# A change to a kernel

A Trainium2 kernel in Tile. Each change is traced through the code before it is run; then its result is given, and at the end why.

## The inputs

From the reference program:

~~~python
D_MODEL = 1024
BATCH = 1
SEQ = 512
DEPTH = 2
N_EVEN = (DEPTH + 1) // 2
N_ODD = DEPTH // 2
EPS = 1e-6
NEG_INF = -1e30
Q_BLOCK = 128
FOX_WIDTH = D_MODEL // 2
FOX_HEAD_DIM = 64
FOX_HEADS = FOX_WIDTH // FOX_HEAD_DIM
SC_WIDTH = D_MODEL - FOX_WIDTH
SC_GROUPS = SC_WIDTH // 64
SC_K = 3
AB_IN = 3 * FOX_WIDTH + FOX_HEADS + 3 * SC_WIDTH
LRU_WIDTH = D_MODEL
LRU_BW = 256
LRU_BLOCKS = LRU_WIDTH // LRU_BW
RG_CONV_K = 4
RG_C = 8.0
RG_MIN_RAD = 0.9
RG_MAX_RAD = 0.999
MEM_LEN = 256
MEM_HEADS = 4
MEM_HEAD_DIM = D_MODEL // MEM_HEADS
D_FF = ((8 * D_MODEL // 3 + 255) // 256) * 256
kernel_name = "fox_shortconv_rglru_sandwich_hybrid"
_drawn_inputs = setup_inputs
def setup_inputs(seed: int = 0) -> dict:
    key = jax.random.key(seed)
    ks = iter(jax.random.split(key, 40))
    dense = lambda shape, fan_in: jax.random.normal(next(ks), shape, jnp.float32) * (fan_in ** -0.5)
    gain = lambda shape: 1.0 + 0.02 * jax.random.normal(next(ks), shape, jnp.float32)
    small = lambda shape: 0.01 * jax.random.normal(next(ks), shape, jnp.float32)
    x = jax.random.normal(next(ks), (BATCH, SEQ, D_MODEL), jnp.float32)
    mem = jax.random.normal(next(ks), (BATCH, MEM_LEN, D_MODEL), jnp.float32)
    rad = jax.random.uniform(next(ks), (N_ODD, LRU_WIDTH), jnp.float32, RG_MIN_RAD, RG_MAX_RAD)
    c_lam = -jnp.log(jnp.expm1(-jnp.log(rad) / RG_C))
    return {
        "x": x,
        "mem": mem,
        "g_mix_pre": gain((DEPTH, D_MODEL)),
        "g_mix_post": gain((DEPTH, D_MODEL)),
        "g_cross_pre": gain((DEPTH, D_MODEL)),
        "g_mem": gain((DEPTH, D_MODEL)),
        "g_cross_post": gain((DEPTH, D_MODEL)),
        "g_ffn_pre": gain((DEPTH, D_MODEL)),
        "g_ffn_post": gain((DEPTH, D_MODEL)),
        "w_xq": dense((DEPTH, D_MODEL, D_MODEL), D_MODEL),
        "w_xkv": dense((DEPTH, D_MODEL, 2 * D_MODEL), D_MODEL),
        "w_xo": dense((DEPTH, D_MODEL, D_MODEL), D_MODEL),
        "w_ffn_gu": dense((DEPTH, D_MODEL, 2 * D_FF), D_MODEL),
        "w_ffn_down": dense((DEPTH, D_FF, D_MODEL), D_FF),
        "ab_w_in": dense((N_EVEN, D_MODEL, AB_IN), D_MODEL),
        "ab_b_f": jax.random.uniform(next(ks), (N_EVEN, FOX_HEADS), jnp.float32, 2.0, 5.0),
        "ab_conv_w": dense((N_EVEN, SC_K, SC_WIDTH), SC_K),
        "ab_w_out": dense((N_EVEN, D_MODEL, D_MODEL), D_MODEL),
        "c_w_in": dense((N_ODD, D_MODEL, 2 * LRU_WIDTH), D_MODEL),
        "c_conv_w": dense((N_ODD, RG_CONV_K, LRU_WIDTH), RG_CONV_K),
        "c_conv_b": small((N_ODD, LRU_WIDTH)),
        "c_w_a": dense((N_ODD, LRU_BLOCKS, LRU_BW, LRU_BW), LRU_BW),
        "c_b_a": small((N_ODD, LRU_BLOCKS, LRU_BW)),
        "c_w_i": dense((N_ODD, LRU_BLOCKS, LRU_BW, LRU_BW), LRU_BW),
        "c_b_i": small((N_ODD, LRU_BLOCKS, LRU_BW)),
        "c_lam": c_lam,
        "c_w_out": dense((N_ODD, LRU_WIDTH, D_MODEL), LRU_WIDTH),
    }
def setup_inputs(seed=0):
    import zlib
    import numpy as np
    out = dict(_drawn_inputs(seed))
    spreads = {}
    factors = {'g_mix_post': 2.845,
     'g_cross_pre': 3.239,
     'g_cross_post': 2.915,
     'g_ffn_pre': 2.957,
     'g_ffn_post': 4.167,
     'c_conv_b': 3.391,
     'c_b_a': 49.107,
     'c_b_i': 24.685}
    for name, (base, spread) in spreads.items():
        noise = np.random.default_rng([zlib.crc32(name.encode()), seed]).standard_normal(out[name].shape)
        drawn = base * np.exp(spread * noise) if base else spread * noise
        out[name] = __import__('jax').numpy.asarray(drawn.astype(out[name].dtype))
    for name, factor in factors.items():
        out[name] = (out[name] * factor).astype(out[name].dtype)
    return out
~~~

## The kernel

This version passes the check below. Parts that the changes do not touch are left out, as marked.

~~~python
from contextlib import ExitStack, nullcontext
import concourse.bass as bass
import concourse.tile as tile
from concourse import mybir
from concourse.masks import make_identity
from concourse._compat import with_exitstack
F32 = mybir.dt.float32
F32R = mybir.dt.float32r
BF16 = mybir.dt.bfloat16
AF = mybir.ActivationFunctionType
ALU = mybir.AluOpType
PE = mybir.EngineType.PE
P = 128
SEQ = 512
D = 1024
KT = D // P
NT = SEQ // P
MEM = 256
# ... lines 19 to 21 left out
TAIL = 8
# ... lines 23 to 26 left out
GB = 6
WS = 4
# ... lines 29 to 37 left out
def trunk_kernel(ctx: ExitStack, tc: tile.TileContext, a: dict, out: bass.AP):
# ... lines 39 to 43 left out
    wst = ctx.enter_context(tc.tile_pool(name="wst", bufs=WS))
    wlo = ctx.enter_context(tc.tile_pool(name="wlo", bufs=WLO))
    whi = ctx.enter_context(tc.tile_pool(name="whi", bufs=WHI))
    gains = ctx.enter_context(tc.tile_pool(name="gains", bufs=GB))
    sp = ctx.enter_context(tc.tile_pool(name="sp", bufs=SB))
    tiny = ctx.enter_context(tc.tile_pool(name="tiny", bufs=20))
    psA = ctx.enter_context(tc.tile_pool(name="psA", bufs=4, space=bass.MemoryType.PSUM))
    psB = ctx.enter_context(tc.tile_pool(name="psB", bufs=4, space=bass.MemoryType.PSUM))
    dram = ctx.enter_context(tc.tile_pool(name="dram", bufs=1, space=bass.MemoryType.DRAM))
    def bankA():
        return psA.tile([P, 512], F32, tag="A", name="bA")
    def bankB():
        return psB.tile([P, 512], F32, tag="B", name="bB")
    def group(name):
        return gpool.tile([P, 4, 512], F32R, tag="g", name=name)
    def sbuf(name, n=512):
        return sp.tile([P, 516], F32, tag="s", name=name)[:, :n]
    def f(ap):
        return ap.bitcast(F32)
# ... lines 63 to 81 left out
    def load_gain(ap, engine=nc.scalar):
        gs = []
        for hf in range(2):
            g = gains.tile([P, 512], F32, tag="gain", name="gain")
            engine.dma_start(out=g, in_=ap[hf * 512:(hf + 1) * 512].partition_broadcast(P))
            gs.append(g)
        return gs
    def split_w(st, nk, c):
        hi = whi.tile([P, nk, c], F32R, tag="wh", name="wh")
        lo = wlo.tile([P, nk, c], F32R, tag="wl", name="wl")
        split_out(st, hi, lo)
        return hi, lo
    def load_raw(w, k0, nk, c0, c):
        st = wst.tile([P, nk, c], F32, tag="st", name="st")
# ... lines 96 to 101 left out
    def load_rows(w, k0, n, c0):
        lo, hi = group("rl"), group("rh")
        for j in range(0, n, 2):
            js = slice(j, j + 2)
            split_out(load_raw(w, k0 + j, 2, c0, 512), hi[:, js, :], lo[:, js, :])
        return hi, lo
    copies, adds = [], []
    loads = [-1 << 30]
    pool = [None]
    def pace(load):
        loads[0] += 1
        if loads[0] > 0 and loads[0] % (COPIES + 1) and copies:
            with tc.issue_after(load.ins):
                copies.pop(0)()
    def spend(n, behind=None):
        if behind is not None:
            pool[0] = nc.gpsimd.tensor_copy(out=stats("at")[:, 0:1], in_=behind).ins
        for _ in range(min(n, len(adds))):
            with tc.issue_after(pool[0]):
                pool[0] = adds.pop(0)().ins
    vectors = (
        ("rcw", a["c_conv_w"][0].rearrange("j (m p) -> (j m) p", p=P)),
        ("rcb", a["c_conv_b"][0].rearrange("(m p) -> m p", p=P)),
        ("rba", a["c_b_a"][0].rearrange("n (m p) -> (n m) p", p=P)),
        ("rbi", a["c_b_i"][0].rearrange("n (m p) -> (n m) p", p=P)),
        ("lam", a["c_lam"][0].rearrange("(m p) -> m p", p=P)),
# ... lines 128 to 133 stand in the diff
        off[name] = off.get("end", 0)
        off["end"] = off[name] + ap.shape[0]
    bf = const.tile([8, 1], F32, name="bf")
    chan = const.tile([P, P], F32, name="chan")
    def ch(name, i, n=1):
        return chan[:, off[name] + i:off[name] + i + n]
    def log1p(e, w, s):
        nc.vector.tensor_scalar_add(out=w, in0=e, scalar1=2.0)
        nc.vector.reciprocal(out=w, in_=w)
        nc.vector.tensor_tensor(out=s, in0=e, in1=w, op=ALU.mult)
        nc.vector.tensor_tensor(out=w, in0=s, in1=s, op=ALU.mult)
# ... lines 145 to 156 left out
    def setup_chan():
        nc.scalar.dma_start(out=bf, in_=a["ab_b_f"].rearrange("o h -> h o"))
        rows = sbuf("rows", P)
# ... lines 160 to 165 left out
        t0, t1, t2 = (sbuf(n, 8) for n in ("lt0", "lt1", "lt2"))
# ... lines 167 to 190 left out
        return tiny.tile([P, 8], F32, tag="st", name=name)
    def row_stats(xt, both=False):
        st = stats("pre")
        for hf in range(2):
            src = xt[:, hf * 512:(hf + 1) * 512]
            if both and hf:
                nc.vector.tensor_tensor_reduce(
                    out=sbuf("sq"), in0=src, in1=src, scale=1.0, scalar=0.0, op0=ALU.mult, op1=ALU.add,
                    accum_out=st[:, hf:hf + 1],
                )
            else:
                sumsq(src, st[:, hf:hf + 1])
        return rstd(st)
    def scaled(xt, g, r):
        hs = []
# ... lines 206 to 215 left out
    class Feat:
        def __init__(self, hi, lo):
            self.hi, self.lo = hi, lo
    def new_hT():
        hi = [group("hTh") for _ in range(2)]
        lo = [group("hTl") for _ in range(2)]
        ft = Feat([hi[k // 4][:, k % 4, :] for k in range(KT)], [lo[k // 4][:, k % 4, :] for k in range(KT)])
        ft.ghi, ft.glo, ft.raw = hi, lo, None
        return ft
# ... lines 225 to 235 left out
    def half_T(hT, k, half):
        if hT.hi:
            cols = slice(half * 256, half * 256 + 256)
# ... lines 239 to 241 left out
    def put_T(hT, t, hs, bank=bankB):
        for hf in range(2):
            ps = bank()
            for j in range(4):
                nc.tensor.transpose(
                    out=ps[:, j * P:(j + 1) * P], in_=hs[hf][:, j * P:(j + 1) * P], identity=ident
                )
            v = ps.rearrange("p (k c) -> p k c", k=4)
            sl = slice(t * P, (t + 1) * P)
            if hT.raw:
                nc.scalar.copy(out=hT.raw[hf][:, :, sl], in_=v)
            hi, lo = dst_T(hT, hf, t)
            last = (
                nc.scalar.copy(out=hi, in_=v).ins,
# ... lines 256 to 262 stand in the diff
                c = 2 * kk + t
                src = hss[t][j // 2][:, (j % 2 * 2 + kk) * P:(j % 2 * 2 + kk + 1) * P]
# ... lines 265 to 274 stand in the diff
        nc.tensor.matmul(out=ps, lhsT=wl, rhs=xh, start=False, stop=last)
    def w_chunk(w, c0):
        return [load_w(w, 4 * kh, 4, c0, 256) for kh in range(2)]
    def ws_steps(w, c0, hT, then):
        ws = w_chunk(w, c0)
        banks = [bankA() for _ in range(2)]
        for kh in range(2):
            wh, wl = ws[kh]
            for m, ps in enumerate(banks):
                for kk in range(4):
                    k = 4 * kh + kk
                    ms = slice(m * P, (m + 1) * P)
# ... lines 287 to 289 left out
    def ws_gemm(w, c0, hT):
        got = []
        for _ in ws_steps(w, c0, hT, got.extend):
            pass
        return got
    def weave(main, side):
        need, done = 0, 0
        alive = True
        def advance():
            nonlocal need, done, alive
            done = 0
            try:
                need = next(side)
# ... lines 303 to 315 left out
    def ws_gemm_split(wss, hT, hook):
        banks = [[bankA() for _ in range(2)] for _ in wss]
        for half in range(2):
            cols = slice(half * 256, half * 256 + 256)
            for i, ws in enumerate(wss):
                for m in range(2):
                    for kh in range(2):
                        wh, wl = ws[kh]
# ... lines 324 to 331 left out
    class Winograd:
        def __init__(self, hT):
            self.hT = hT
        def sums(self):
            r0, r1 = self.hT.raw
            e, l = slice(0, 256), slice(256, 512)
            a21, a11, a22, a12 = r0[:, :, e], r0[:, :, l], r1[:, :, e], r1[:, :, l]
            sub = lambda o, i0, i1: lambda: nc.vector.tensor_tensor(out=o, in0=i0, in1=i1, op=ALU.subtract)
            steps = {"n1": sub(a22, a21, a22), "n3": sub(a21, a21, a11),
# ... lines 341 to 360 left out
        def prepare(self, r):
# ... lines 362 to 364 left out
            tt = wst.tile([P, 4, 256], F32, tag="st", name="tt")
# ... lines 366 to 369 left out
                return (whi.tile([P, 4, n], F32R, tag="wh", name="wh"),
                        wlo.tile([P, 4, n], F32R, tag="wl", name="wl"))
            w1, w2, w3, w4 = parts_g(), parts_w(P), parts_w(256), parts_g()
            raws = {1: (r0, w1), 2: (t2, w2), 3: (tt, w3), 4: (r1, w4)}
            add = lambda o, i0, i1: lambda: nc.vector.tensor_tensor(out=o, in0=i0, in1=i1, op=ALU.add)
# ... lines 375 to 438 left out
    def split_out(src, hi, lo, scale=None):
        if scale is None:
            nc.scalar.copy(out=hi, in_=src)
            nc.vector.tensor_tensor(out=lo, in0=src, in1=f(hi), op=ALU.subtract)
        else:
            nc.scalar.mul(out=hi, in_=src, mul=scale)
            nc.vector.scalar_tensor_tensor(
                out=lo, in0=src, scalar=scale, in1=f(hi), op0=ALU.mult, op1=ALU.subtract
            )
    class OutProj:
        def __init__(self, w, y, nk, g_post, g_pre, hT, first=bankA, second=bankB, final=False):
            self.w, self.y, self.nk = w, y, nk
            self.gains = g_post, g_pre
            self.hT, self.final = hT, final
            self.first, self.second = first, second
            self.banks = None
            self.tails = {}
            self.gate = None
            self.hs = [None] * NT
# ... lines 458 to 464 left out
        def half0_steps(self, ks, first, last):
            if first:
                with tc.issue_after(self.gate) if self.gate else nullcontext():
                    self.g_post = load_gain(self.gains[0])
                self.banks = [self.first() for _ in range(NT)]
            for k in ks:
                wt = load_w(self.w, k, 2, 0, 512)
                for kk in range(2):
                    for t in range(NT):
                        self.mm(self.banks[t], t, wt, kk, k + kk, first and k == ks[0] and kk == 0,
                                last and k == ks[-1] and kk == 1)
                        yield 1
            if last:
                self.st = [stats("post") for _ in range(NT)]
                self.yA = []
                for t in range(NT):
                    sumsq(self.banks[t], self.st[t][:, 0:1])
                    ya = sbuf("ya")
                    nc.vector.tensor_tensor(out=ya, in0=self.banks[t], in1=self.g_post[0], op=ALU.mult)
                    self.yA.append(ya)
        def half0(self, ks, first, last):
            for _ in self.half0_steps(ks, first, last):
                pass
        def load_tail(self, k):
            self.tails[k] = load_rows(self.w, k, min(4, self.nk - k), 512)
        def half1(self, extra=()):
# ... lines 491 to 527 left out
        def next(self, t, after=()):
            with ExitStack() as order:
                for ins in after:
                    order.enter_context(tc.issue_after(ins))
                self.hs[t] = prenorm(x[t], self.g_pre)
        def transpose(self, t, bank=bankB):
            return put_T(self.hT, t, self.hs[t], bank)
# ... lines 535 to 539 left out
    class DownProj(OutProj):
        NJ = NFF // 2
        NG = (NFF + 3) // 4
        ORDER = (("a11", "b11"), ("a22", "t4"), ("n3", "t3"), ("s2", "t2"), ("n1", "t1"), ("a12", "b21"), ("n4", "b22"))
        RAW = {"b11": (0, 0), "b12": (0, 1), "b21": (1, 0), "b22": (1, 1)}
        A = {"a21": 0, "n3": 0, "a11": 1, "n1": 1, "a22": 2, "s2": 2, "n4": 2, "a12": 3}
        SUMS = {"n3": ("a21", "a11"), "s2": ("a22", "n3"), "n1": ("a11", "s2"), "n4": ("a12", "s2")}
        GROUPS = 0, 1, 2, 4, 3, 5
        KEPT = 4
        def __init__(self, layer, g_post, g_pre, hT, final):
            super().__init__(a["w_ffn_down"][layer], None, NFF, g_post, g_pre, hT, final=final)
            self.sums = {n: dram.tile([self.NJ * P, 512], F32, name=f"{n}_{layer}") for n in ("t1", "t2", "t3", "t4")}
            self.y = dram.tile([P, self.NG, 4, 2, 256], F32, name=f"y_{layer}")
            self.raw, self.parts, self.st, self.wt, self.stg = {}, {}, {}, {}, {}
            self.items = [(pr, i) for pr in self.ORDER for i in self.GROUPS]
            self.follow = self.follow_w = None
            self.hs_ = {}
        def rows(self, name, j0, j1):
            if name in self.RAW:
                t, c = self.RAW[name]
                return self.w.rearrange("(j t p) n -> t p j n", t=2, p=P)[t][:, j0:j1, c * 512:c * 512 + 512]
            return self.sums[name].rearrange("(j p) n -> p j n", p=P)[:, j0:j1, :]
        def plan(self):
            for js in ((0, 2), (2, 4), (4, 6), (6, 8), (8, self.NJ)):
                for to, frm, add in (("t3", "b12", "b22"), ("t2", "b11", "t3"), ("t4", "b21", "t2"), ("t1", "b11", "b12")):
                    copies.append(lambda to=to, frm=frm, js=js: nc.sync.dma_start(
                        out=self.rows(to, *js), in_=self.rows(frm, *js)))
                    adds.append(lambda to=to, add=add, js=js: nc.gpsimd.dma_start(
                        out=self.rows(to, *js), in_=self.rows(add, *js), accum_op=ALU.add))
# ... lines 569 to 577 left out
                v = self.stg[jp] = wst.tile([P, 2, 2, 256], F32, tag="st", name="yr")
# ... lines 579 to 592 left out
        def operand(self, name, i):
            return self.raw[i][:, self.A[name], 0:self.width(i)]
        def sub(self, o, n):
            x_, y_ = self.SUMS[o]
            i = self.GROUPS[n]
            nc.vector.tensor_tensor(
                out=self.operand(o, i), in0=self.operand(x_, i), in1=self.operand(y_, i), op=ALU.subtract)
# ... lines 600 to 616 left out
            self.st[s] = wst.tile([P, j1 - j0, 512], F32, tag="st", name="st")
# ... lines 618 to 629 left out
                self.wt[s] = [pool.tile([P, n, 512], F32R, tag=tag, name=tag) for pool, tag in ((whi, "wh"), (wlo, "wl"))]
# ... lines 631 to 641 left out
            hi = whi.tile([P, 4, 256], F32R, tag="wh", name="wh")
            lo = wlo.tile([P, 4, 256], F32R, tag="wl", name="wl")
# ... lines 644 to 662 left out
        def square(self, t, hf, src):
            if t not in self.sq:
                self.sq[t] = stats("post")
            sumsq(src, self.sq[t][:, hf:hf + 1])
        def gain(self, hf, c, to=None):
            nc.vector.tensor_tensor(out=c if to is None else to, in0=c, in1=self.g_post[hf], op=ALU.mult)
        def root(self, t):
            self.r[t] = rstd(self.sq[t])
        def add(self, t, c):
            r = self.r[t]
            for hf in range(2):
                xs = x[t][:, hf * 512:(hf + 1) * 512]
                nc.vector.scalar_tensor_tensor(out=xs, in0=c[hf], scalar=r, in1=xs, op0=ALU.mult, op1=ALU.add)
                if self.final:
                    engine = nc.sync if t > 1 else nc.gpsimd
                    engine.dma_start(out=out[0, t * P:(t + 1) * P, hf * 512:(hf + 1) * 512], in_=xs)
# ... lines 679 to 684 left out
        def scale_raw(self, t):
            self.hs[t] = [sbuf("h") for _ in range(2)]
            for hf, h in enumerate(self.hs[t]):
                nc.scalar.mul(out=h, in_=x[t][:, hf * 512:(hf + 1) * 512], mul=self.r[t])
        def run(self):
            N, M, KEPT = self.NG, len(self.items), self.KEPT
# ... lines 691 to 751 left out
            late = range(M - KEPT, M)
# ... lines 753 to 782 left out
            self.add(3, (p1[1], yb[1]))
            if more:
                self.square_x(3)
                self.scale(2)
                self.root(3)
        def pairs(self, *js):
            for j in js:
                put_T_pair(self.hT, self.hs, j, "gp")
        def hook(self, m):
            if m == 2:
                self.transpose(2)
# ... lines 794 to 799 stand in the diff
        for t in range(2):
            st = stats("mem")
# ... lines 802 to 811 left out
    def memory_T(layer, bank):
        raw = f(group("mTr")).rearrange("p a (b c) -> p (a b) c", c=MEM)
        ghi, glo = group("mTh"), group("mTl")
        vhi = ghi.rearrange("p a (b c) -> p (a b) c", c=MEM)
        vlo = glo.rearrange("p a (b c) -> p (a b) c", c=MEM)
# ... lines 817 to 820 left out
        def turn(t):
            for hf in range(2):
# ... lines 823 to 827 left out
                nc.scalar.copy(out=raw[:, hf * 4:hf * 4 + 4, t * P:(t + 1) * P], in_=ps.rearrange("p (k c) -> p k c", k=4))
        def parts(ks):
            for k in ks:
                g = ch("gm", 8 * layer + k)
                nc.scalar.mul(out=vhi[:, k, :], in_=raw[:, k, :], mul=g)
                nc.vector.scalar_tensor_tensor(
                    out=vlo[:, k, :], in0=raw[:, k, :], scalar=g, in1=f(vhi[:, k, :]), op0=ALU.mult, op1=ALU.subtract
                )
        def last():
            turn(1)
            nc.gpsimd.dma_start(out=memT, in_=raw)
            parts(range(KT))
# ... lines 840 to 852 stand in the diff
                for k in range(KT):
                    wh, wl = ws[k // 4]
# ... lines 855 to 861 stand in the diff
            for k2 in range(0, KT, 2):
                wh, wl = load_w(w, k2, 2, D + nh * 512, 512)
                for kk in range(2):
                    k = k2 + kk
                    for j in range(2):
                        ts = slice(j * P, (j + 1) * P)
                        nc.tensor.matmul(out=banks[j], lhsT=vhi[:, k, ts], rhs=wh[:, kk, :], start=k == 0, stop=False)
                        nc.tensor.matmul(out=banks[j], lhsT=vhi[:, k, ts], rhs=wl[:, kk, :], start=False, stop=False)
# ... lines 870 to 875 stand in the diff
        wq = a["w_xq"][layer]
        scale = -1.0 / 16.0
        o = Feat([None] * KT, [None] * KT)
        qs, ps_, pts = {}, {}, {}
        def q_head(h):
            banks = ws_gemm(wq, h * 256, hT)
            q = group("q")
            for m in range(2):
                split_out(banks[m], q[:, m, :], q[:, 2 + m, :], scale)
            qs[h] = q
            spend(3, f(q)[:, 3, 511:512])
        def scores(h):
            q = qs[h]
            pt = f(group("p")).rearrange("p a (b c) -> p (a b) c", c=MEM)
            for i2 in range(2):
                ps = bankB().rearrange("p (i c) -> p i c", c=MEM)
                for i in range(2):
                    ts = slice((2 * i2 + i) * P, (2 * i2 + i + 1) * P)
# ... lines 894 to 922 left out
        def av(h):
            og = group("o")
            for m in range(2):
                ps = bankB()
                c0 = h * 256 + m * P
                for j in range(2):
                    cs = slice(c0 % 512, c0 % 512 + P)
# ... lines 930 to 945 left out
        proj.y = o
# ... lines 947 to 958 left out
        def act(jp, s, ub):
            ym = proj.y_rows(jp)
            for m in range(2):
                nc.vector.tensor_tensor(out=ym[m], in0=pair(s[m]), in1=pair(ub[m]), op=ALU.mult)
            proj.put_y(jp)
# ... lines 964 to 1001 left out
    def fox(proj):
        w = a["ab_w_in"][0]
        H = 8
        hT = new_hT()
        vg = [group("v") for _ in range(2)]
        vhl = [vg[t // 2].rearrange("p a b -> p (a b)")[:, (t % 2) * 1024:(t % 2) * 1024 + 1024] for t in range(NT)]
        banks = [bankA() for _ in range(NT)]
# ... lines 1009 to 1030 left out
        with tc.manual_schedule(engines={PE, mybir.EngineType.Activation, mybir.EngineType.DVE}):
            load_x(0)
            nc.sync.dma_start(out=grow[0:1], in_=a["g_mix_pre"][0:1, 0:512])
            g1 = gains.tile([P, 512], F32, tag="gain", name="gain")
# ... lines 1035 to 1040 left out
            def whi_v(k0):
                hi = whi.tile([P, 2, 512], F32R, tag="wh", name="wh")
                lo = wlo.tile([P, 2, 512], F32R, tag="wl", name="wl")
# ... lines 1044 to 1054 left out
            hs = scaled(x[0], g, r)
# ... lines 1056 to 1063 left out
            hs = scaled(x[1], g, r)
# ... lines 1065 to 1072 left out
            hs = scaled(x[2], g, r)
# ... lines 1074 to 1079 left out
            hs = scaled(x[3], g, r)
# ... lines 1081 to 1090 left out
        st = load_raw(w, 0, KT, 3 * FOXW, 32)
        wf = whi.tile([P, KT, 64], F32R, tag="wh", name="wf")
# ... lines 1093 to 1097 left out
        z, e, t1, t2 = (sbuf(n)[0:H] for n in ("z", "e", "t1", "t2"))
        proj.gate = nc.scalar.copy(out=e, in_=ps[32:32 + H]).ins
# ... lines 1100 to 1104 left out
        log1p(e, t1, t2)
        nc.vector.scalar_tensor_tensor(
            out=z, in0=z, scalar=0.0, in1=e, op0=ALU.min, op1=ALU.subtract
        )
        nc.vector.memset(t1, 1.0)
        nc.vector.tensor_tensor_scan(
            out=e, data0=t1, data1=z, initial=0.0, op0=ALU.mult, op1=ALU.add
# ... lines 1112 to 1136 stand in the diff
            g = qk[m]
            cb, ag = [], []
            for s in range(2):
                c = sbuf("cb")
                nc.gpsimd.dma_start(out=c, in_=cum[2 * m + s].partition_broadcast(P))
                cb.append(c)
                ag.append(group("pT"))
            pg, p1, gb = f(group("p")), sbuf("p1"), group("pT2")
            pt = [(pg[:, 2 * s, 384:512], p1[:, 256 * s:256 * s + 256], pg[:, 2 * s, 0:384], pg[:, 2 * s + 1, :])
                  for s in range(2)]
            for i in range(NT):
                n1 = (i + 1) * P
                n = max(256, n1)
                bk = [bankB(), bankB()]
                ts = slice(i * P, (i + 1) * P)
# ... lines 1152 to 1172 left out
            lo = [(ag[s][:, 2, :], ag[s][:, 3, :], gb[:, s, 256:512]) for s in range(2)]
            for s in range(2):
                for o, js in enumerate(((0,), (1, 3), (2,))):
                    ps = bankB()
                    n = 0
                    for j in js:
                        for i in range(j, NT):
                            nc.tensor.transpose(
                                out=ps[:, n:n + P], in_=pt[s][i][:, j * P:(j + 1) * P], identity=ident
                            )
                            n += P
# ... lines 1184 to 1190 stand in the diff
                    o, c = TO[j]
                    n = SEQ - j * P
                    lhs = vhl[j][:, (2 * m + s) * P:(2 * m + s + 1) * P]
                    for q, src in enumerate((hi[s][o], lo[s][o])):
                        nc.tensor.matmul(out=ps[:, j * P:], lhsT=lhs, rhs=src[:, c:c + n],
                                         start=j == 0 and q == 0, stop=j == NT - 1 and q == 1)
                own, other = slice(64 * s, 64 * s + 64), slice(64 - 64 * s, 128 - 64 * s)
# ... lines 1198 to 1205 stand in the diff
            def put_c(banks):
# ... lines 1207 to 1218 stand in the diff
                        out=c, in0=t[:, 1:513], scalar=cw[1], in1=c, op0=ALU.mult, op1=ALU.add
                    )
                    nc.vector.scalar_tensor_tensor(
                        out=c, in0=t[:, 0:512], scalar=cw[0], in1=c, op0=ALU.mult, op1=ALU.add
# ... lines 1223 to 1232 stand in the diff
        def main():
# ... lines 1234 to 1244 stand in the diff
                while ("qk", m) not in done:
                    yield 1
# ... lines 1247 to 1258 stand in the diff
                c = 2 * n + m
                t = sbuf("ur", 515)
                nc.gpsimd.memset(t[:, 0:3], 0.0)
                nc.scalar.copy(out=t[:, 3:515], in_=banks[m])
                u = f(PU[n][:, m, :])
                cw = [ch("rcw", 8 * j + c) for j in range(4)]
                nc.vector.tensor_scalar(out=u, in0=t[:, 3:515], scalar1=cw[3], scalar2=ch("rcb", c),
                                        op0=ALU.mult, op1=ALU.add)
                for j in (2, 1, 0):
                    nc.vector.scalar_tensor_tensor(out=u, in0=t[:, j:j + 512], scalar=cw[j], in1=u,
                                                   op0=ALU.mult, op1=ALU.add)
                split_out(u, U[n][:, m, :], U[n][:, 2 + m, :])
        def gates(n):
            st = wst.tile([P, 4, 256], F32, tag="st", name="st")
            for i, nm in enumerate(("c_w_a", "c_w_i")):
                pace(nc.sync.dma_start(out=st[:, 2 * i:2 * i + 2, :], in_=a[nm][0, n].rearrange("(k p) d -> p k d", p=P)))
            wh, wl = split_w(st, 4, 256)
            Q[n] = group("q")
            banks = {}
            for i in range(2):
                for m in range(2):
                    ps = bankB()
                    for k in range(2):
                        ms = slice(m * P, (m + 1) * P)
                        mm3(ps, wh[:, 2 * i + k, ms], wl[:, 2 * i + k, ms], U[n][:, k, :], U[n][:, 2 + k, :],
# ... lines 1284 to 1289 stand in the diff
                nc.scalar.activation(out=tl, in_=banks[0, m], func=AF.Tanh, scale=0.5, bias=hba[:, c:c + 1])
                nc.scalar.activation(out=bx, in_=banks[1, m], func=AF.Tanh, scale=0.5, bias=hba[:, 8 + c:9 + c])
                nc.scalar.activation(out=al, in_=tl, func=AF.Exp, scale=lamh[:, c:c + 1], bias=lamh[:, c:c + 1])
                nc.scalar.activation(out=tl, in_=tl, func=AF.Tanh, scale=lamh[:, c:c + 1], bias=lamh[:, c:c + 1])
                nc.vector.scalar_tensor_tensor(out=bx, in0=bx, scalar=1.0, in1=u, op0=ALU.add, op1=ALU.mult)
                nc.vector.tensor_tensor(out=u, in0=al, in1=al, op=ALU.mult)
                nc.vector.scalar_tensor_tensor(out=tl, in0=u, scalar=1.0, in1=tl, op0=ALU.add, op1=ALU.mult)
            nc.scalar.activation(out=Qf[:, 0:2, :], in_=Qf[:, 0:2, :], func=AF.Sqrt, scale=-0.25)
            for m in range(2):
                al, tl, bx = Pf[:, 2 + m, :], Qf[:, m, :], Qf[:, 2 + m, :]
# ... lines 1300 to 1306 stand in the diff
                s = sbuf("ge")
                nc.scalar.activation(out=s, in_=gp, func=AF.Square)
                nc.vector.tensor_scalar(out=s, in0=s, scalar1=0.044715, scalar2=1.0, op0=ALU.mult, op1=ALU.add)
# ... lines 1310 to 1318 stand in the diff
        conv(1, b1)
        conv(2, ws_gemm(w, D + 512, hT))
        gates(0)
        conv(3, ws_gemm(w, D + 768, hT))
        gates(1)
        gelu(0, ws_gemm(w, 0, hT))
        gates(2)
# ... lines 1326 to 1355 stand in the diff
        hT = new_hT() if layer == 0 else None
        pf.hT = hT
        ffn(layer, hTf, pc, pf)
        prev = pf
_INS = ['x', 'mem', 'g_mix_pre', 'g_mix_post', 'g_cross_pre', 'g_mem', 'g_cross_post', 'g_ffn_pre', 'g_ffn_post', 'w_xq', 'w_xkv', 'w_xo', 'w_ffn_gu', 'w_ffn_down', 'ab_w_in', 'ab_b_f', 'ab_conv_w', 'ab_w_out', 'c_w_in', 'c_conv_w', 'c_conv_b', 'c_w_a', 'c_b_a', 'c_w_i', 'c_b_i', 'c_lam', 'c_w_out']
def kernel(**inputs):
    import numpy as _np
    import concourse.bacc as _bacc
    from concourse.bass_utils import run_bass_kernel_spmd as _run
# ... lines 1365 to 1377 left out
~~~

## The check

Each version is built for the chip and then run in the instruction-level simulator with its race detector on. The run must end, and the outputs must be finite and agree with the reference within bounds. A version can fail by a data race, a semaphore race, a deadlock, NaN or inf, wrong values, a read of memory that it has not written, or a refusal by the build. The simulator fills memory that was never written with NaN and refuses most reads of bytes that still belong to an earlier tile. Tile gives a tile its slot at its first write; tiles of one tag take their slots in the order in which the code first writes them, while other ready work may be reordered; a deadlock over slots is found when the kernel is built.

## Change 1, to the kernel above

~~~diff
--- before.py
+++ after.py
@@ -128,6 +128,7 @@
         ("scw", a["ab_conv_w"][0].rearrange("j (m p) -> (j m) p", p=P)),
         ("gm", a["g_mem"].rearrange("l (m p) -> (l m) p", p=P)),
         ("gp", a["g_mix_pre"][1].rearrange("(m p) -> m p", p=P)),
+        ("gc", a["g_cross_pre"].rearrange("l (m p) -> (l m) p", p=P)),
     )
     off = {}
     for name, ap in vectors:
@@ -256,7 +257,7 @@
                 nc.vector.tensor_tensor(out=lo, in0=v, in1=f(hi), op=ALU.subtract).ins,
             )
         return last
-    def put_T_pair(hT, hss, j, gain):
+    def put_T_pair(hT, hss, j, gain, i0=0, cols=slice(0, 256)):
         ps = bankB()
         for kk in range(2):
             for t in range(2):
@@ -265,10 +266,10 @@
                 nc.tensor.transpose(out=ps[:, c * P:(c + 1) * P], in_=src, identity=ident)
         ks = [(2 * j + kk, ps[:, kk * 256:kk * 256 + 256]) for kk in range(2)]
         for k, v in ks:
-            nc.scalar.mul(out=hT.hi[k][:, 0:256], in_=v, mul=ch(gain, k))
+            nc.scalar.mul(out=hT.hi[k][:, cols], in_=v, mul=ch(gain, i0 + k))
         for k, v in ks:
-            nc.vector.scalar_tensor_tensor(out=hT.lo[k][:, 0:256], in0=v, scalar=ch(gain, k), in1=f(hT.hi[k][:, 0:256]),
-                                           op0=ALU.mult, op1=ALU.subtract)
+            nc.vector.scalar_tensor_tensor(out=hT.lo[k][:, cols], in0=v, scalar=ch(gain, i0 + k),
+                                           in1=f(hT.hi[k][:, cols]), op0=ALU.mult, op1=ALU.subtract)
     def mm3(ps, wh, wl, xh, xl, first, last):
         nc.tensor.matmul(out=ps, lhsT=wh, rhs=xh, start=first, stop=False)
         nc.tensor.matmul(out=ps, lhsT=wh, rhs=xl, start=False, stop=False)
@@ -794,6 +795,155 @@
                 self.scale(3)
             elif m == 3:
                 self.transpose(3)
+    class MixProj(DownProj):
+        PIECES = tuple((n, j) for n in ("a11", "n3") for j in range(2)) + tuple(
+            (n, j) for j in range(2) for n in ("a22", "a12")) + tuple((n, j) for n in ("s2", "n1", "n4") for j in range(2))
+        B = {"a11": "b11", "n3": "t3", "a22": "t4", "a12": "b21", "s2": "t2", "n1": "t1", "n4": "b22"}
+        PLACE = {"a21": (0, 0), "n3": (0, 0), "a11": (0, 1), "n1": (0, 1), "a22": (1, 0), "s2": (1, 0),
+                 "a12": (1, 1), "n4": (1, 1)}
+        SUMS = {"n3": ("a21", "a11"), "s2": ("a22", "n3"), "n1": ("a11", "s2"), "n4": ("a12", "s2")}
+        def __init__(self, layer, w, one, banks):
+            OutProj.__init__(self, w, None, KT, a["g_mix_post"][layer], None, None)
+            self.layer, self.tile0, self.bank_of = layer, (one, 4 - one), banks
+            self.sums = {n: dram.tile([4 * P, 512], F32, name=f"m{n}_{layer}") for n in ("t1", "t2", "t3", "t4")}
+            self.raws, self.parts, self.wt, self.bk, self.sq, self.r = {}, {}, {}, {}, {}, {}
+        def rows(self, name, j0, j1):
+            if name in self.RAW:
+                t, c = self.RAW[name]
+                k = self.tile0[t]
+                return self.w.rearrange("(k p) n -> p k n", p=P)[:, k + j0:k + j1, c * 512:c * 512 + 512]
+            return self.sums[name].rearrange("(j p) n -> p j n", p=P)[:, j0:j1, :]
+        def plan(self):
+            for to, frm, add in (("t3", "b12", "b22"), ("t2", "b11", "t3"), ("t4", "b21", "t2"), ("t1", "b11", "b12")):
+                for js in ((0, 2), (2, 4)):
+                    copies.append(lambda to=to, frm=frm, js=js: nc.sync.dma_start(
+                        out=self.rows(to, *js), in_=self.rows(frm, *js)))
+                    adds.append(lambda to=to, add=add, js=js: nc.gpsimd.dma_start(
+                        out=self.rows(to, *js), in_=self.rows(add, *js), accum_op=ALU.add))
+        def act(self, half, i):
+            if half not in self.raws:
+                self.raws[half] = f(group("yr"))
+            return self.raws[half][:, i, :]
+        def operand(self, name, js):
+            h, e = self.PLACE[name]
+            return self.raws[h][:, js, e * 256:e * 256 + 256]
+        def sub(self, o, js=slice(0, 4)):
+            x_, y_ = self.SUMS[o]
+            nc.vector.tensor_tensor(out=self.operand(o, js), in0=self.operand(x_, js), in1=self.operand(y_, js), op=ALU.subtract)
+        def split(self, name, js=slice(0, 4)):
+            if name not in self.parts:
+                g = group("yp")
+                self.parts[name] = g[:, :, 0:256], g[:, :, 256:512]
+            split_out(self.operand(name, js), *(p[:, js, :] for p in self.parts[name]))
+        def first_pair(self, j):
+            js = slice(2 * j, 2 * j + 2)
+            self.sub("n3", js)
+            self.split("a11", js)
+            self.split("n3", js)
+        def split2(self, i):
+            if "a22" not in self.parts:
+                hi, lo = group("yh"), group("yl")
+                for name, e in (("a22", 0), ("a12", 1)):
+                    self.parts[name] = hi[:, :, e * 256:e * 256 + 256], lo[:, :, e * 256:e * 256 + 256]
+                self.second = hi, lo
+            split_out(self.raws[1][:, i, :], *(g[:, i, :] for g in self.second))
+        def need(self, s):
+            for i in range(len(self.wt), min(s + 1, len(self.PIECES))):
+                name, j = self.PIECES[i]
+                st = wst.tile([P, 2, 512], F32, tag="st", name="st")
+                pace(nc.sync.dma_start(out=st, in_=self.rows(self.B[name], 2 * j, 2 * j + 2)))
+                self.wt[i] = split_w(st, 2, 512)
+        def piece(self, s):
+            name, j = self.PIECES[s]
+            self.need(s + 2)
+            if j == 0:
+                self.bk[name] = [self.bank_of[name]() for _ in range(2)]
+            wh, wl = self.wt[s]
+            hi, lo = self.parts[name]
+            for kk in range(2):
+                k = 2 * j + kk
+                for t in range(2):
+                    ts = slice(t * P, t * P + P)
+                    bk = self.bk[name][t]
+                    nc.tensor.matmul(out=bk, lhsT=hi[:, k, ts], rhs=wh[:, kk, :], start=k == 0, stop=False)
+                    nc.tensor.matmul(out=bk, lhsT=hi[:, k, ts], rhs=wl[:, kk, :], start=False, stop=False)
+                    nc.tensor.matmul(out=bk, lhsT=lo[:, k, ts], rhs=wh[:, kk, :], start=False, stop=k == 3)
+                    yield 1
+        def run(self, *ss):
+            for s in ss:
+                for _ in self.piece(s):
+                    pass
+        def keep(self, name):
+            g = f(group("c_" + name))
+            one, two = ([g[:, 2 * h + t, :] for t in range(2)] for h in range(2))
+            if name == "a11":
+                with tc.issue_after(self.gate) if self.gate else nullcontext():
+                    self.g_post = load_gain(self.gains[0])
+                self.p1, self.q = one, two
+            else:
+                self.v, self.c21 = one, two
+            for t in range(2):
+                nc.scalar.copy(out=one[t], in_=self.bk[name][t])
+        def finish(self, turns, ahead):
+            tt = lambda o, i0, i1, op: nc.vector.tensor_tensor(out=o, in0=i0, in1=i1, op=op)
+            bk, two = self.bk, range(2)
+            self.run(8, 9)
+            for o in ("n1", "n4"):
+                self.sub(o)
+                self.split(o)
+            turns[0]()
+            self.need(12)
+            for t in two:
+                tt(self.q[t], bk["s2"][t], self.p1[t], ALU.subtract)
+            self.run(10, 11)
+            for t in two:
+                tt(self.v[t], self.v[t], self.q[t], ALU.add)
+                tt(self.c21[t], bk["a22"][t], self.v[t], ALU.subtract)
+                self.square(t, 0, self.c21[t])
+            for t in two:
+                tt(self.p1[t], bk["a12"][t], self.p1[t], ALU.add)
+                self.square(2 + t, 0, self.p1[t])
+            turns[1]()
+            ws = ahead()
+            for t in two:
+                tt(self.q[t], bk["n1"][t], self.q[t], ALU.add)
+                tt(self.v[t], bk["n1"][t], self.v[t], ALU.add)
+                self.square(t, 1, self.v[t])
+            self.run(12, 13)
+            return ws
+        def tail(self, c):
+            two = range(2)
+            if c == 0:
+                for t in two:
+                    nc.vector.tensor_tensor(out=self.q[t], in0=self.bk["n4"][t], in1=self.q[t], op=ALU.add)
+                    self.square(2 + t, 1, self.q[t])
+                for t in two:
+                    self.gain(0, self.c21[t])
+                    self.gain(1, self.v[t])
+                    self.root(t)
+                    self.add(t, (self.c21[t], self.v[t]))
+            elif c == 1:
+                for t in two:
+                    self.next_raw(t)
+                for t in two:
+                    self.gain(0, self.p1[t])
+                    self.gain(1, self.q[t])
+            elif c == 2:
+                for t in (2, 3):
+                    self.root(t)
+                    self.add(t, (self.p1[t - 2], self.q[t - 2]))
+                self.pairs(0)
+            elif c == 3:
+                for t in (2, 3):
+                    self.next_raw(t)
+            else:
+                self.pairs(1)
+        def next_raw(self, t):
+            self.r[t] = row_stats(x[t])
+            self.scale_raw(t)
+        def pairs(self, h):
+            for j in range(4):
+                put_T_pair(self.hT, self.hs[2 * h:2 * h + 2], j, "gc", 8 * self.layer, slice(h * 256, h * 256 + 256))
     memT = dram.tile([P, KT, MEM], F32, name="memT")
     def memory_rows():
         mg = group("mem")
@@ -840,13 +990,12 @@
         if layer:
             return vhi, vlo, (lambda: parts(range(4)), lambda: parts(range(4, KT)))
         return vhi, vlo, (lambda: turn(0), last)
-    def memory_kv(layer, vhi, vlo, between):
+    def memory_kv(layer, vhi, vlo, ws, between):
         w = a["w_xkv"][layer]
         kh_, kl_ = group("kh"), group("kl")
         kh = kh_.rearrange("p a (b c) -> p (a b) c", c=MEM)
         kl = kl_.rearrange("p a (b c) -> p (a b) c", c=MEM)
         for c in range(4):
-            ws = w_chunk(w, c * 256)
             ps = bankA()
             for m in range(2):
                 ms = slice(m * P, (m + 1) * P)
@@ -855,7 +1004,9 @@
                     mm3(ps[:, m * MEM:(m + 1) * MEM], wh[:, k % 4, ms], wl[:, k % 4, ms],
                         vhi[:, k, :], vlo[:, k, :], k == 0, k == KT - 1)
             split_out(ps, kh_[:, c, :], kl_[:, c, :])
-        between()
+            if c < 3:
+                ws = w_chunk(w, (c + 1) * 256)
+            between(c)
         vh, vl = group("vh"), group("vl")
         for nh in range(2):
             banks = [bankA() for _ in range(2)]
@@ -870,6 +1021,8 @@
                         nc.tensor.matmul(out=banks[j], lhsT=vlo[:, k, ts], rhs=wh[:, kk, :], start=False, stop=k == KT - 1)
             for j in range(2):
                 split_out(banks[j], vh[:, 2 * j + nh, :], vl[:, 2 * j + nh, :])
+            if nh == 0:
+                between(4)
         return kh, kl, vh, vl
     def cross(layer, hT, kv, proj, hTf):
         kh, kl, vh, vl = kv
@@ -1112,25 +1265,22 @@
         )
         cum = dram.tile([H, SEQ], F32, name="cum")
         nc.gpsimd.dma_start(out=cum, in_=e)
-        y = Feat([None] * KT, [None] * KT)
-        yg, qk, cs = {}, {}, {}
+        qk, cs = {}, {}
         done = set()
         TO = [(0, 0), (1, 0), (2, 0), (1, 384)]
-        def y_group(m):
-            if m not in yg:
-                yg[m] = group("y")
-                y.hi[m], y.lo[m] = yg[m][:, 0, :], yg[m][:, 1, :]
-                y.hi[4 + m], y.lo[4 + m] = yg[m][:, 2, :], yg[m][:, 3, :]
-            return yg[m]
         def qk_pairs(m0):
             def put_q(banks):
                 for i in range(2):
                     qk[m0 + i] = group("qk")
                     split_out(banks[i], qk[m0 + i][:, 0, :], qk[m0 + i][:, 1, :], -0.125)
+                if m0:
+                    spend(1, f(qk[m0])[:, 0, 0:1])
             def put_k(banks):
                 for i in range(2):
                     split_out(banks[i], qk[m0 + i][:, 2, :], qk[m0 + i][:, 3, :])
                     done.add(("qk", m0 + i))
+                if m0:
+                    spend(2, f(qk[m0])[:, 2, 0:1])
             yield from ws_steps(w, m0 * P, hT, put_q)
             yield from ws_steps(w, FOXW + m0 * P, hT, put_k)
         def attention(m):
@@ -1184,7 +1334,7 @@
                     split_out(ps[:, 0:n], hi[s][o], lo[s][o])
                     yield 2
             yield 2
-            yt, tmp = sbuf("yt"), sbuf("tmp")
+            yt, tmp = proj.act(1, m), sbuf("tmp")
             for s in range(2):
                 ps = bankB()
                 for j in range(NT):
@@ -1198,8 +1348,6 @@
                 nc.scalar.copy(out=tmp[own], in_=ps[other])
                 nc.vector.tensor_tensor(out=yt[own], in0=ps[own], in1=tmp[own], op=ALU.add)
                 yield 1
-            gy = y_group(m)
-            split_out(yt, gy[:, 0, :], gy[:, 1, :])
             done.add(("y", m))
         def conv(m0):
             base = 3 * FOXW + H + m0 * P
@@ -1207,12 +1355,16 @@
                 for i in range(2):
                     cs[m0 + i] = sbuf("cs")
                     nc.scalar.copy(out=cs[m0 + i], in_=banks[i])
+                if m0:
+                    spend(2, cs[m0][:, 0:1])
             def put_u(banks):
                 for i in range(2):
                     c = cs[m0 + i]
                     t = sbuf("cu", 514)
                     nc.gpsimd.memset(t[:, 0:2], 0.0)
                     nc.vector.tensor_tensor(out=t[:, 2:514], in0=banks[i], in1=c, op=ALU.mult)
+                    if m0 and i:
+                        spend(3, t[:, 2:3])
                     cw = [ch("scw", 4 * j + m0 + i) for j in range(3)]
                     nc.vector.tensor_scalar_mul(out=c, in0=t[:, 2:514], scalar1=cw[2])
                     nc.vector.scalar_tensor_tensor(
@@ -1223,10 +1375,8 @@
                     )
             def put_b(banks):
                 for i in range(2):
-                    c = cs[m0 + i]
-                    nc.vector.tensor_tensor(out=c, in0=c, in1=banks[i], op=ALU.mult)
-                    gy = y_group(m0 + i)
-                    split_out(c, gy[:, 2, :], gy[:, 3, :])
+                    nc.vector.tensor_tensor(out=proj.act(0, m0 + i), in0=cs[m0 + i], in1=banks[i], op=ALU.mult)
+                proj.first_pair(m0 // 2)
             yield from ws_steps(w, base + FOXW, hT, put_c)
             yield from ws_steps(w, base + 2 * FOXW, hT, put_u)
             yield from ws_steps(w, base, hT, put_b)
@@ -1234,11 +1384,24 @@
             yield from conv(0)
             yield from qk_pairs(2)
             yield from conv(2)
-            yield from proj.half0_steps((4, 6), True, False)
+            yield from proj.piece(0)
+            yield from proj.piece(1)
+            proj.keep("a11")
+            yield from proj.piece(2)
+            yield from proj.piece(3)
+            proj.keep("n3")
             yield lambda: ("y", 1) in done
-            yield from proj.half0_steps((0,), False, False)
+            for m in range(2):
+                proj.split2(m)
+            yield from proj.piece(4)
+            yield from proj.piece(5)
             yield lambda: ("y", 3) in done
-            yield from proj.half0_steps((2,), False, True)
+            for m in range(2, 4):
+                proj.split2(m)
+            proj.sub("s2")
+            proj.split("s2")
+            yield from proj.piece(6)
+            yield from proj.piece(7)
         def side():
             yield 6
             for m in range(4):
@@ -1247,12 +1410,10 @@
                 yield from attention(m)
         for _ in qk_pairs(0):
             pass
-        proj.y = y
         weave(main(), side())
     def rglru(hT, prev, proj):
         w = a["c_w_in"][0]
         U, PU, Q = {}, {}, {}
-        y = Feat([None] * KT, [None] * KT)
         def conv(n, banks):
             U[n], PU[n] = group("u"), group("pu")
             for m in range(2):
@@ -1284,6 +1445,8 @@
                             k == 0, k == 1)
                     banks[i, m] = ps
             Qf, Pf = f(Q[n]), f(PU[n])
+            if n < 3:
+                spend(2 + (n == 0), f(U[n])[:, 3, 511:512])
             for m in range(2):
                 c = 2 * n + m
                 al, tl, bx, u = Pf[:, 2 + m, :], Qf[:, m, :], Qf[:, 2 + m, :], Pf[:, m, :]
@@ -1300,7 +1463,6 @@
                 nc.vector.tensor_tensor(out=bx, in0=bx, in1=tl, op=ALU.mult)
                 nc.vector.tensor_tensor_scan(out=tl, data0=al, data1=bx, initial=0.0, op0=ALU.mult, op1=ALU.add)
         def gelu(n, banks):
-            yg = group("y")
             Qf = f(Q[n])
             for m in range(2):
                 gp = banks[m]
@@ -1310,9 +1472,13 @@
                 nc.vector.tensor_tensor(out=s, in0=s, in1=gp, op=ALU.mult)
                 nc.scalar.activation(out=s, in_=s, func=AF.Tanh, scale=GELU_C)
                 nc.vector.scalar_tensor_tensor(out=s, in0=s, scalar=1.0, in1=gp, op0=ALU.add, op1=ALU.mult)
-                nc.vector.tensor_tensor(out=s, in0=s, in1=Qf[:, m, :], op=ALU.mult)
-                split_out(s, yg[:, m, :], yg[:, 2 + m, :], 0.5)
-                y.hi[2 * n + m], y.lo[2 * n + m] = yg[:, m, :], yg[:, 2 + m, :]
+                i = n % 2 * 2 + m
+                nc.vector.scalar_tensor_tensor(out=proj.act(n // 2, i), in0=s, scalar=0.5, in1=Qf[:, m, :],
+                                               op0=ALU.mult, op1=ALU.mult)
+                if n > 1:
+                    proj.split2(i)
+            if n < 2:
+                proj.first_pair(n)
         with tc.manual_schedule(engines={mybir.EngineType.Activation, mybir.EngineType.DVE, mybir.EngineType.Pool}):
             b0, b1 = ws_gemm_split(prev.follow, hT, prev.hook)
         conv(0, b0)
@@ -1326,30 +1492,37 @@
         gelu(1, ws_gemm(w, 256, hT))
         gates(3)
         gelu(2, ws_gemm(w, 512, hT))
-        gelu(3, ws_gemm(w, 768, hT))
-        proj.y = y
-        proj.half0(range(0, KT, 2), True, True)
+        proj.run(0, 1)
+        b3 = ws_gemm(w, 768, hT)
+        proj.keep("a11")
+        proj.need(3)
+        gelu(3, b3)
+        proj.run(2, 3)
+        proj.keep("n3")
+        proj.run(4, 5)
+        proj.sub("s2")
+        proj.split("s2")
+        proj.run(6, 7)
+    BANKS = [{n: bankB if n in late else bankA for n in MixProj.B} for late in (("s2", "n1", "n4"), ("a11", "n3", "a22", "a12"))]
+    mixers = [MixProj(0, a["ab_w_out"][0], 4, BANKS[0]), MixProj(1, a["c_w_out"][0], 0, BANKS[1])]
     hT = prev = None
     for layer in range(2):
-        hTc = new_hT() if layer else None
+        pm = mixers[layer]
         pf = DownProj(layer, a["g_ffn_post"][layer], a["g_mix_pre"][1], None, layer == 1)
         pf.follow_w = a["c_w_in"][0], (D, D + 256)
+        if layer == 0:
+            pm.plan()
         pf.plan()
-        pm = OutProj(a["ab_w_out"][0] if layer == 0 else a["c_w_out"][0], None, KT,
-                     a["g_mix_post"][layer], a["g_cross_pre"][layer], hTc, *((bankA, bankB) if layer == 0 else (bankB, bankA)))
         if layer == 0:
+            mixers[1].plan()
             fox(pm)
-            pm.hT = hTc = new_hT()
         else:
             rglru(hT, prev, pm)
-        vhi, vlo, steps = memory_T(layer, pm.first)
-        pm.half1(steps)
-        pm.next(NT - 1)
+        vhi, vlo, steps = memory_T(layer, bankB if layer else bankA)
+        ws = pm.finish(steps, lambda: w_chunk(a["w_xkv"][layer], 0))
+        pm.hT = hTc = new_hT()
+        kv = memory_kv(layer, vhi, vlo, ws, pm.tail)
         spend(1)
-        def rest():
-            for t in (2, 3):
-                pm.transpose(t)
-        kv = memory_kv(layer, vhi, vlo, rest)
         hTf = new_quads()
         pc = OutProj(a["w_xo"][layer], None, KT, a["g_cross_post"][layer], a["g_ffn_pre"][layer], hTf)
         cross(layer, hTc, kv, pc, hTf)
~~~

### Trace

1. Hunks in order.
- Vector table: `"gc"` adds 16 rows.
- `put_T_pair` gains `i0` and `cols`.
- `MixProj`: seven products, four DRAM sums per layer, tags `g`, `st`, `wh`, `wl`, and banks per product.
- `memory_kv`: takes `ws` and calls `between(c)` five times.
- `fox`: `y_group` gives way to `proj.act`, with spends at `m0 == 2`.
- `rglru`: spends in `gates`, `gelu` writes `proj.act`, pieces are interleaved.
- Driver: `mixers`, three plans, `finish`, `tail`.

2. Does `chan` hold the new rows? The printed entries give rcw 32, rcb 8, rba 8, rbi 8, lam 8, scw 12, gm 16, gp 8, which is 100. With `gc` it is 116, and `chan` has 128 columns. `ch("gc", 8*layer + k)` reaches 15 at most. The old caller `put_T_pair(self.hT, self.hs, j, "gp")` keeps the defaults 0 and 0:256.

3. Are the products the right algebra? Row 1 is tokens 256:512 (`"a11": (0, 1)`), row 2 is tokens 0:256. `sub` gives n3 = a21-a11, s2 = a22-n3 = a11-a21+a22, n1 = a11-s2 = a21-a22, n4 = a12-s2. The plan gives t3 = b12+b22, t2 = b11+t3, t4 = b21+t2, t1 = b11+b12.
 - a11·b11 + a12·b21 is C11 directly.
 - q = s2·t2 - p1; v = n3·t3 + q = -a21·b11 + a22·(b11+b12+b22). Then a22·t4 - v = a21·b11 + a22·b21 = C21.
 - v + n1·t1 = a21·b12 + a22·b22 = C22.
 - q + n1·t1 + n4·b22 = a11·b12 + a12·b22 = C12.
 All four agree. C21 and C22 are added to `x[0]`, `x[1]` and C11 and C12 to `x[2]`, `x[3]`, which matches the token halves.

4. Do in-place sums destroy an operand still needed? n3 lands on a21, and a21 has no later reader. s2 lands on a22 after the four `split2` calls saved a22. n1 lands on a11 after `split("a11")`; n4 lands on a12, likewise split. Full-width subs run only after both `first_pair` calls.

5. K order: layer 0 has `tile0 = (4, 0)`; convolution writes `act(0, ...)` (tiles 4 to 7) and attention writes `act(1, m)` (tiles 0 to 3). Layer 1 has (0, 4), and `act(n // 2, n % 2 * 2 + m)` fills tiles 0 to 7. Weight rows use `k + j0`, so they match. Pieces 4 and 5 are j=0 of a22 and a12, which need heads 0 and 1 only; `("y", 1) in done` stands in front of them.

6. Are the DRAM sums written before they are read in code order? The first weight load of t3 is piece 2, loaded by `self.need(s + 2)` in piece 0, after `conv(2)`. Spends up to there: 1 + 2 + 2 + 3 = 8, and layer 0's mixer has 4 × 2 = 8 adds at the head of the queue because `pm.plan()` precedes `pf.plan()`. So the adds are enough.

7. Each add also needs its copy first. Copies leave through `pace`, gated by `loads[0] > 0`. Before the first spend, code has issued qk(0) 4, conv(0) 6 and qk(2) q 2 chunk loads, 12 in all. The place that sets `loads[0]` and the value of COPIES are left out, so this is not decided here.

8. Layer 1's mixer has 8 adds behind 20 of the first down projection. `gates` spends 3 + 2 + 2 = 7. One more must have left in layer 0, which therefore has to spend 21 after `fox`. Visible: 3 × 4 heads and `spend(1)`, 13 in all; other spends may lie in left-out lines. The previous version needed 20 per layer and `min(n, len(adds))` hides a surplus. The 8th add is t1 rows 2:4, read as piece 11 in `finish`. Open, resting on unprinted lines.

9. PSUM banks, layer 0. A has 4: a11 2, n3 2, then a22 2 and a12 2 after the `keep` copies release the first four. At `turns[0]()` a22 and a12 hold all four A banks, and `memory_T` was given `bankA`. Can that cycle? The turn waits for c21 = bk["a22"] - v to release a bank. That op needs q and v, which need s2 (already run, on B) and the kept groups; nothing in it depends on the turn or on pieces 10 and 11. Pieces 10 and 11 use B: s2 2 + n1 2 = 4. The DVE work may proceed while the transposes wait, as this region is outside every `manual_schedule` that lists DVE. The chain ends.

10. n4 wants two B banks: s2's are released by the q subtraction. `memory_kv` then takes A, free after the a22 and a12 reads and the turn copies.

11. Layer 1: early products on B, where `gates(3)` has finished reading; s2, n1, n4 on A. n4 takes s2's pair; the first kv bank takes n1's pair, released by the q and v adds before `run(12, 13)`. n4's own release is in `tail(0)`, after kv chunk 0, and chunk 1 fits the other n1 bank. No cycle.

12. Groups, tag `g`, whose count is left out. In `fox` while `conv(2)` overlaps attention: hT 4, vg 2, qk 2, attention 4, yr 2, yp 2, which is 16 at most. The old form had 2 y groups, later 3, instead of these last 4. The `c_` groups come after the hT reads of `conv(2)`. In `rglru`, three groups after `gelu(0)` replace one, at a point where U and PU of block 0 and 1 are gone: about 13. So the groups grow here, against a count that is left out.

13. Weight slots: `need(s+2)` keeps three pieces live, and `ahead()` adds two before pieces 12 and 13. Those pieces already own their slots and their matmuls need no later slot, so a wait there resolves.

14. Legality of the new operands. `spend` copies read SBUF columns (qk, cs, t, U), so GpSimd touches no PSUM. Each new DVE tensor op has at most one PSUM tensor: `bk["s2"]` against p1, `bk["a22"]` against v, `bk["n4"]` against q. The Trainium skill states that a second PSUM input would read as zeros; none occurs. Matmul outputs are 512 fp32, one bank, one group with `start=k == 0` per bank.

15. Normalisation: `square` runs on ungained c21, v, p1, q before `gain`, both columns filled before `root`. `g_post` is loaded in `keep("a11")`. `tail` order: x rows 0 and 1 updated at c=0, scaled at 1, transposed at 2; rows 2 and 3 at 2, 3 and 4. `pm.hT` is set before the tail, and `cross` reads hTc after both `pairs`.

16. Weighing. Algebra, banks, indices and operands close on printed lines. The riskiest new access is the read of `self.sums` in `need`; for layer 0 the eight spends in front of `yield from proj.piece(0)` close the adds. Copy pacing and the single add left over for layer 1 rest on left-out lines; a missed copy would be a read of unwritten DRAM, a missed add would give wrong values. The spend pattern 2 + (n == 0) fits a count of 21. The forecast is a pass.

Verdict before the run: it passes the check (chance of passing: 70 in 100).

### Result

The version passed the check. It also gave the right result on a Trainium2 chip.

## Why change 1 passed

A near version deadlocked:

~~~text
DeadlockException: Deadlock detected!
Tile bA_2081 (needed by I-2082, InstMatmult from kernel.py::968) is waiting for a slot of tag 'A' of pool 'psA' (bufs=4); all of that tag's slots are held by bA_1925, bA_1926, bA_1946, bA_1947.
Tile wh_2180 (needed by I-2182, InstTensorCopy from kernel.py::442) is waiting for a slot of tag 'wh' (without tag= or offset=, a tile's tag is its name) of pool 'whi' (bufs=4); all of that tag's slots are held by wh_2038, wh_2059, wh_2096, wh_2119.
[cut]
~~~

From that version to this one (the hunks that bear on the fault; 8 others are left out):

~~~diff
--- before.py
+++ after.py
@@ -871,11 +875,14 @@
                     pass
         def keep(self, name):
+            g = f(group("c_" + name))
+            one, two = ([g[:, 2 * h + t, :] for t in range(2)] for h in range(2))
             if name == "a11":
                 with tc.issue_after(self.gate) if self.gate else nullcontext():
                     self.g_post = load_gain(self.gains[0])
-                g1, g2 = f(group("c1")), f(group("c2"))
-                self.p1, self.v, self.q, self.c21 = ([g[:, 2 * h + t, :] for t in range(2)] for g in (g1, g2) for h in range(2))
+                self.p1, self.q = one, two
+            else:
+                self.v, self.c21 = one, two
             for t in range(2):
-                nc.scalar.copy(out=(self.p1 if name == "a11" else self.v)[t], in_=self.bk[name][t])
+                nc.scalar.copy(out=one[t], in_=self.bk[name][t])
         def finish(self, turns, ahead):
             tt = lambda o, i0, i1, op: nc.vector.tensor_tensor(out=o, in0=i0, in1=i1, op=op)
@@ -883,6 +890,6 @@
             self.run(8, 9)
             for o in ("n1", "n4"):
-                self.sub(o, 1)
-                self.split(o, 1)
+                self.sub(o)
+                self.split(o)
             turns[0]()
             self.need(12)
~~~

The riskiest place is `turns[0]()` in `finish` for layer 0. There a22 and a12 hold all four slots of `psA`, and `memory_T` was given `bankA`. The transposes can get a bank only when `c21 = bk["a22"] - v` or `p1 = bk["a12"] + p1` has run. Both wait for q.

In the passing version `keep` puts q beside p1 in `c_a11` and c21 beside v in `c_n3`. The copies of a11 and n3 first write both groups long before the turn, so these subtractions need no new slot.

The near version put q and c21 in a second group, `c2`, which nothing writes before `finish`. Its first write stood after `turns[0]()`, whose copy first writes `mTr`, also of tag `g`. The rule given with the task is that tiles of one tag are first written in code order. So `c2` waited for `mTr`, `mTr` for bank `bA_2081`, and that bank for q and c21.

The message shows `bA_2081` waiting on two pairs, `bA_1925`/`bA_1926` and `bA_1946`/`bA_1947`, likely a22 and a12. The wait for `tag 'g'` is not in the printed part, which is cut. The `wh_2180` wait is likely a consequence. This one change alone was not run.

The trace in hindsight. Step 9 decided it: it asked whether the turn and the a22 banks form a cycle, and closed it with "the kept groups". It did not say why those groups are safe, namely that both are first written in `keep`, before `mTr`; step 12 only counted groups. Step 5 is wrong in one word: pieces 4 and 5 need `attention(0)` and `attention(1)`, which are heads 0 to 3 (`2 * m + s`), not heads 0 and 1; the wait on `("y", 1)` covers them all the same. Steps 7 and 8 rested on left-out lines (the place that sets `loads[0]` anew, COPIES, further spends). The pass shows that the copies and the add left over for layer 1 came in time. The group total in step 12 had no printed limit and is settled by the build.

To carry over. When results that free PSUM banks are moved into new tiles, check that those tiles are first written before any same-tag tile whose first write itself waits for those banks.
